# A change to a kernel

A Trainium2 kernel in Tile. Each change is traced through the code before it is run; then its result is given, and at the end why.

## The inputs

From the reference program:

~~~python
D_MODEL = 1024
BATCH = 1
SEQ = 512
DEPTH = 1
CHUNK = 64
Q_BLOCK = 128
GLA_HEADS = 4
GLA_DK = 64
GLA_DV = 128
GLA_LOWRANK = 16
GLA_TAU = 16.0
FOX_HEADS = 8
FOX_HD = 64
D_FF = 2816
CONV_W = 3
EPS = 1e-6
GLA_WIDTH = GLA_HEADS * GLA_DV
FOX_WIDTH = FOX_HEADS * FOX_HD
IN_SPLITS = (GLA_HEADS * GLA_DK, GLA_HEADS * GLA_DK, GLA_WIDTH, GLA_WIDTH, GLA_LOWRANK,
             FOX_WIDTH, FOX_WIDTH, FOX_WIDTH, FOX_HEADS, D_MODEL, D_MODEL)
IN_COLS = sum(IN_SPLITS)
IN_OFFSETS = tuple(int(v) for v in np.cumsum(IN_SPLITS)[:-1])
kernel_name = 'hybrid_gla_fox_convffn_block'
_drawn_inputs = setup_inputs
def setup_inputs(seed: int = 0) -> dict:
    key = jax.random.key(seed)
    ks = jax.random.split(key, 20)
    L = DEPTH
    nrm = jax.random.normal
    return {
        'x': nrm(ks[0], (BATCH, SEQ, D_MODEL), jnp.float32),
        'norm_mix_g': 1.0 + 0.02 * nrm(ks[1], (L, D_MODEL), jnp.float32),
        'w_in': nrm(ks[2], (L, D_MODEL, IN_COLS), jnp.float32) * D_MODEL ** -0.5,
        'gla_alpha_w2': nrm(ks[3], (L, GLA_LOWRANK, GLA_HEADS * GLA_DK), jnp.float32) * GLA_LOWRANK ** -0.5,
        'gla_alpha_b': 0.1 * nrm(ks[4], (L, GLA_HEADS * GLA_DK), jnp.float32),
        'gla_out_norm_g': 1.0 + 0.02 * nrm(ks[5], (L, GLA_WIDTH), jnp.float32),
        'fox_forget_b': 3.0 + nrm(ks[6], (L, FOX_HEADS), jnp.float32),
        'fox_q_norm_g': 1.0 + 0.02 * nrm(ks[7], (L, FOX_HD), jnp.float32),
        'fox_k_norm_g': 1.0 + 0.02 * nrm(ks[8], (L, FOX_HD), jnp.float32),
        'gate_b': 0.1 * nrm(ks[9], (L, 2, D_MODEL), jnp.float32),
        'w_gla_branch': nrm(ks[10], (L, GLA_WIDTH, D_MODEL), jnp.float32) * GLA_WIDTH ** -0.5,
        'w_fox_branch': nrm(ks[11], (L, FOX_WIDTH, D_MODEL), jnp.float32) * FOX_WIDTH ** -0.5,
        'w_out': nrm(ks[12], (L, D_MODEL, D_MODEL), jnp.float32) * D_MODEL ** -0.5,
        'norm_ffn_g': 1.0 + 0.02 * nrm(ks[13], (L, D_MODEL), jnp.float32),
        'w_up': nrm(ks[14], (L, D_MODEL, 2 * D_FF), jnp.float32) * D_MODEL ** -0.5,
        'conv_w': nrm(ks[15], (L, CONV_W, D_FF), jnp.float32) * CONV_W ** -0.5,
        'conv_b': 0.02 * nrm(ks[16], (L, D_FF), jnp.float32),
        'w_down': nrm(ks[17], (L, D_FF, D_MODEL), jnp.float32) * D_FF ** -0.5,
        'norm_final_g': 1.0 + 0.02 * nrm(ks[18], (D_MODEL,), jnp.float32),
    }
def setup_inputs(seed=0):
    import zlib
    import numpy as np
    out = dict(_drawn_inputs(seed))
    spreads = {}
    factors = {'norm_mix_g': 3.38,
     'gla_alpha_b': 3.805,
     'gla_out_norm_g': 8.0,
     'fox_q_norm_g': 8.0,
     'fox_k_norm_g': 8.0,
     'gate_b': 3.737,
     'norm_ffn_g': 11.284,
     'conv_b': 16.702,
     'norm_final_g': 8.444}
    for name, (base, spread) in spreads.items():
        noise = np.random.default_rng([zlib.crc32(name.encode()), seed]).standard_normal(out[name].shape)
        drawn = base * np.exp(spread * noise) if base else spread * noise
        out[name] = __import__('jax').numpy.asarray(drawn.astype(out[name].dtype))
    for name, factor in factors.items():
        out[name] = (out[name] * factor).astype(out[name].dtype)
    return out
~~~

## The kernel

This version passes the check below. Parts that the changes do not touch are left out, as marked.

~~~python
from contextlib import ExitStack
from itertools import islice
import concourse.bass as bass
import concourse.tile as tile
from concourse import mybir
from concourse._compat import with_exitstack
from concourse.masks import make_identity
F32 = mybir.dt.float32
F32R = mybir.dt.float32r
BF16 = mybir.dt.bfloat16
I32 = mybir.dt.int32
AF = mybir.ActivationFunctionType
ALU = mybir.AluOpType
AX = mybir.AxisListType
PSUM = bass.MemoryType.PSUM
P = 128
T = 512
NT = T // P
D = 1024
KD = D // P
DFF = 2816
NF = DFF // P
CH = 64
NC = T // CH
GH, GDK, GDV, GLR = 4, 64, 128, 16
FH, FD = 8, 64
EPS = 1e-6
TAU = 16.0
C_MIX, C_FFN, C_AB, C_OG, C_GB, C_CW, C_CB, C_FB, C_QG, C_KG = 0, 8, 16, 18, 22, 38, 104, 126, 127, 128
NPP = 129
H = T // 2
KB = NF // 2
# ... lines 33 to 39 stand in the diff
WF = 4 * P + 64
NRAW = 2
NW = 3
NCL = 2
NSS = (NF - NCL) // 2
SLOT = {1: -1, 5: 0, 3: 2, 2: 4, 6: 5, 7: 8, 4: 10}
EARLY = (6, 7)
COPY_AT = [10 + i for i in range(24)]
ADD_AT = [32 + i if i < 10 else 42 + (i - 10) * 20 // 14 for i in range(24)]
OUT = (1, 5, 2, 3, 6, 7, 4)
HELD = (3, 4)
OSUM = (1, 3)
PAIR = ((5, 0), (5, 1), (1, 0), (1, 1), (3, 0), (3, 1), (6, 0), (6, 1), (2, 0), (7, 0), (7, 1), (2, 1), (4, 0), (4, 1))
def c_of_piece(i):
    order = []
    for c in range(-GAHEAD, KD):
        order += ([None] if c + GAHEAD < KD else []) + ([c] if c >= 0 else [])
# ... lines 57 to 60 left out
def hybrid_kernel(ctx: ExitStack, tc, xT, xt, wp, wu, wd, wf, pp, aw2, fing, out):
    nc = tc.nc
    mm = nc.tensor.matmul
    cpool = ctx.enter_context(tc.tile_pool(name="cpool", bufs=1))
    wpool = ctx.enter_context(tc.tile_pool(name="wpool", bufs=1))
    banks_of = {}
    es_ps = [None]
    def psum(**tags):
# ... lines 69 to 71 left out
        for tag, bufs in tags.items():
            banks_of[tag] = es_ps[0].enter_context(
                tc.tile_pool(name="ps_" + tag, bufs=bufs, space=PSUM, reuse_waits="tile")
            )
    def bank(tag):
        return banks_of[tag].tile([P, 512], F32, tag=tag, name="ps_" + tag)
    def pmm():
        return bank("mm")
    def pax():
        return bank("ax")
    ctx.callback(lambda: es_ps[0].close())
    psum(mm=4, ax=4)
# ... lines 84 to 88 left out
    def parts_at(at, found, todo):
        parts = [(i, b, slice(j * 1024, min((j + 1) * 1024, KB * 512))) for i, b in todo for j in range(NPB)]
        for n, part in zip(at, parts):
            found.setdefault(n, []).append(part)
# ... lines 93 to 96 left out
    recipes += [(w, None, 1024, "raw" if i < 2 else "rawz") for i, w in enumerate(wps[:8])]
    at_pair = {}
    for p, r in PAIR:
        k11, k21, k12, k22 = (wps[i + r] for i in (12, 14, 8, 10))
        new, before, place = {
            1: (k11, None, "rawz"), 2: (k21, None, "rawz"), 3: (k22, None, "rawp"), 7: (k12, 3, None),
            5: (k12, None, "raw"), 6: (k22, 5, None), 4: (k21, 6, None),
        }[p]
        at_pair[p, r] = len(recipes)
        recipes.append((new, at_pair[before, r] if before else None, 1024, place))
# ... lines 107 to 110 left out
    def fresh(w):
        nonlocal rotation
        recipes.append((w, None, 1024, "raw" if rotation % 4 > 1 else "rawz"))
        rotation += 1
    at_branch = {}
    for i, w in enumerate(wps[16:n_out]):
# ... lines 117 to 123 left out
    for p in OUT[1:]:
        for r in range(2):
# ... lines 126 to 130 left out
            recipes.append((new[r], at_out[before, r] if before else None, 1024, place))
    recipes += [(w, None, 1024, "raw" if i > 1 else "rawz") for i, w in enumerate(wps[n_out + 8 :])]
    steps = sorted((7 * g + at, g, p) for g in range(NSS) for p, at in SLOT.items())
    steps = [(g, p) for _, g, p in steps]
# ... lines 135 to 140 left out
    for b in down_blocks:
        for i in range(NPB):
            m = min(1024, KB * 512 - i * 1024)
            last_pieces.append((b[:, i * 1024 : i * 1024 + m], None, m, last_places[len(last_pieces) % 6]))
    NP = len(recipes) + len(steps) + len(last_pieces)
    at_last = []
    for g, p in steps:
        u11, u12, u21, u22 = (wu[i][:, g * 1024 : (g + 1) * 1024] for i in range(4))
        new, before, place = {
            1: (u11, None, "raw"), 2: (u21, None, "raw"), 3: (u22, None, place_of(g, 1)), 7: (u12, 3, None),
            5: (u12, None, place_of(g, 0)), 6: (u22, 5, None), 4: (u21, 6, None),
        }[p]
        at_step[g, p] = len(recipes)
        recipes.append((new, at_step[g, before] if before else None, 1024, place))
        if g == NSS - 1 and p in EARLY:
            at_last.append(len(recipes))
            recipes.append(last_pieces[len(at_last) - 1])
    for r in last_pieces[len(at_last) :]:
        at_last.append(len(recipes))
        recipes.append(r)
    then = {}
    def behind(n, *what):
        then.setdefault(n, []).append(what)
    for r in range(2):
        behind(KD + 1, "load", at_pair[5, r])
        behind(KD + 3 + r, "sum", at_pair[5, r], at_pair[1, r])
        for p, q in ((5, 6), (3, 7), (6, 4)):
            behind(at_pair[p, r], "add", at_pair[q, r])
        for p, q in ((5, 6), (3, 7), (6, 4)):
            behind(at_out[p, r], "add", at_out[q, r])
        behind(at_branch[OSUM[0] + r], "load", at_out[5, r])
        behind(at_branch[OSUM[1] + r], "sum", at_out[5, r], at_out[1, r])
    for g in range(NSS):
        for p, q in ((5, 6), (3, 7), (6, 4)):
            behind(at_step[g, p], "add", at_step[g, q])
        if g + 1 < NSS:
            if g > 0:
                behind(at_step[g, 2], "first sum", at_step[g + 1, 5], at_step[g + 1, 1])
# ... lines 179 to 186 left out
    for n, i in zip(freed, at_last):
# ... lines 188 to 191 left out
    def load_raw(n):
        new, _, m, place = recipes[n]
# ... lines 194 to 200 left out
    def first_sum(n, other, after):
        for i in range(4):
            c = slice(i * 256, (i + 1) * 256)
# ... lines 204 to 209 left out
    def split_next():
# ... lines 211 to 214 left out
        if n in spare:
            hi, lo = spare[n]()
        else:
            hi = wpool.tile([P, 1024], F32R, tag="wh", name="wh", bufs=NW)
            lo = wpool.tile([P, 1024], F32R, tag="wl", name="wl", bufs=NW)
        if n < KD:
            if n > 0:
                nc.scalar.copy(out=hi[:, :WF], in_=raw)
            else:
                first_copy.append(nc.vector.tensor_copy(out=hi[:, :WF], in_=raw))
            nc.vector.tensor_sub(out=lo[:, :512], in0=raw[:, :512], in1=hi[:, :512].bitcast(F32))
            nc.vector.tensor_sub(out=hi[:, WF : WF + 64], in0=raw[:, 512:WF], in1=hi[:, 512:WF].bitcast(F32))
        else:
            nc.scalar.copy(out=hi[:, :m], in_=raw[:, :m])
            nc.vector.tensor_sub(out=lo[:, :m], in0=raw[:, :m], in1=hi[:, :m].bitcast(F32))
        splits.append((hi, lo))
        for what, i, *other in then.get(n, ()):
            if what == "load":
                load_raw(i)
            elif what == "add":
                raws[i] = raw
                added[:] = [nc.gpsimd.dma_start(raw, recipes[i][0], accum_op=ALU.add)]
            elif what == "sum":
                dma_behind(lo, raws[i], recipes[other[0]][0], accum_op=ALU.add)
            else:
                first_sum(i, *other, after=added[0])
        for i, b, c in adds_at.get(n, ()):
            dma_behind(lo, wsum[i][:, c], b[:, c], accum_op=ALU.add)
    def dma_behind(lo, out, in_, **k):
        now = nc.gpsimd.tensor_copy(out=tick, in_=lo[:, 0:1].bitcast(F32))
# ... lines 245 to 258 left out
    def mm3(ps, ah, al, bh, bl, start, stop, **k):
        mm(ps, lhsT=ah, rhs=bh, start=start, stop=False, **k)
        mm(ps, lhsT=ah, rhs=bl, start=False, stop=False, **k)
        mm(ps, lhsT=al, rhs=bh, start=False, stop=stop, **k)
    def feature_tile(ps, w, xh, xl, w0=0, nk=KD, m=P):
# ... lines 264 to 267 left out
    def token_group(xh, xl, done, n_pieces=4, per=2):
        banks = []
        last = n_pieces * per - 1
# ... lines 271 to 293 left out
        for _ in range(3):
# ... lines 295 to 300 left out
    for _ in range(NWARM):
        mm(warm, lhsT=zeros[:, :P], rhs=zeros, start=True, stop=True)
    warm1 = cpool.tile([P, 2], F32, name="warm1")
    nc.scalar.activation(out=warm1, in_=zeros[:, :2], func=AF.Square)
    ident = cpool.tile([P, P], F32, name="ident")
# ... lines 306 to 312 left out
    def col(c, rows=P):
# ... lines 314 to 328 left out
        ps = pax()
        for tt in range(NT):
# ... lines 331 to 334 left out
    def spread_rms(dst_t, dst_b):
        ps = pax()
        for tt in range(NT):
            last = mm(
# ... lines 339 to 344 left out
    def fill(n=1 << 30):
        while n > 0 and work:
            try:
                next(work[0])
                n -= 1
            except StopIteration:
                work.pop(0)
# ... lines 352 to 359 left out
    zpool = es_z.enter_context(tc.tile_pool(name="zpool", bufs=1, side="right"))
# ... lines 361 to 373 left out
    gpool = raw_pools["rawp"] = es_g.enter_context(tc.tile_pool(name="gpool", bufs=1))
# ... lines 375 to 380 left out
    first = [pmm(), pmm(), pmm(), pmm(), pax()]
# ... lines 382 to 395 left out
    for k in range(KD):
        nc.scalar.activation(out=xh[k], in_=xrs[k], func=AF.Copy, scale=col(C_MIX + k))
        split_next()
        with tc.issue_after(first_copy[0].ins):
            nc.vector.scalar_tensor_tensor(
                out=xl[k], in0=xrs[k], scalar=col(C_MIX + k), in1=xh[k].bitcast(F32),
                op0=ALU.mult, op1=ALU.subtract,
# ... lines 403 to 405 left out
        else:
            sq = gpool.tile([P, T], F32, tag="sq", name="sq", bufs=2)
            nc.scalar.activation(out=sq, in_=xrs[k], func=AF.Square)
# ... lines 409 to 426 left out
    nc.vector.scalar_tensor_tensor(
        out=gqs, in0=col(C_QG), scalar=FD ** -0.5, in1=col(C_KG), op0=ALU.mult, op1=ALU.mult
    )
    vg = gpool.tile([P, NT, 512], F32, name="vg")
    last_v = []
    def put_v(tt, ps):
        last_v[:] = [nc.scalar.activation(out=vg[:, tt, :], in_=ps, func=AF.Copy, scale=rt[:, tt : tt + 1])]
# ... lines 434 to 438 left out
    nc.scalar.copy(out=fgl, in_=first[4][64:112])
    nc.vector.tensor_add(out=fg, in0=first[4][:48], in1=fgl)
# ... lines 441 to 446 left out
    for ps, dst in zip(first, (kg[:, 0, :], kg[:, 1, :], qg[:, 0, :], qg[:, 1, :])):
        nc.vector.tensor_mul(out=dst, in0=ps, in1=rb)
    fill(4)
# ... lines 450 to 452 left out
    ft, fm = ft8[:FH], fm8[:FH]
    for j in range(2):
        pz = pax()
        mm(pz, lhsT=aw2s[:, j * P : (j + 1) * P], rhs=gls, start=True, stop=True)
        nc.scalar.activation(out=tz[:, j, :], in_=pz, func=AF.Abs, bias=col(C_AB + j))
        nc.vector.tensor_scalar(
            out=mz[:, j, :], in0=pz, scalar1=col(C_AB + j), scalar2=0.0, op0=ALU.add, op1=ALU.min
        )
    nc.scalar.activation(out=ft, in_=fg[:FH], func=AF.Abs, bias=col(C_FB, FH))
    nc.vector.tensor_scalar(out=fm, in0=fg[:FH], scalar1=col(C_FB, FH), scalar2=0.0, op0=ALU.add, op1=ALU.min)
    nc.scalar.activation(out=tz, in_=tz, func=AF.Exp, scale=-1.0)
    nc.scalar.activation(out=ft, in_=ft, func=AF.Exp, scale=-1.0)
    nc.scalar.activation(out=tz, in_=tz, func=AF.Ln, bias=1.0)
    nc.scalar.activation(out=ft, in_=ft, func=AF.Ln, bias=1.0)
    nc.vector.tensor_sub(out=mz, in0=mz, in1=tz)
    bz = tz
    nc.vector.tensor_tensor_scan(
        out=bz.rearrange("p a b -> p (a b)"), data0=rmask, data1=mz.rearrange("p a b -> p (a b)"),
        initial=0.0, op0=ALU.mult, op1=ALU.add,
    )
    nc.vector.tensor_sub(out=ft, in0=ft, in1=fm)
    nc.vector.tensor_tensor_scan(
        out=fm, data0=ones[:FH, 0:1].broadcast_to([FH, T]), data1=ft, initial=0.0, op0=ALU.mult, op1=ALU.add,
    )
    nc.sync.dma_start(nct, fm)
    cbs = {}
    def load_cb(h, qb):
        n = (qb + 1) * P
        cb = cbs[h, qb] = qpool.tile([P, n], F32, tag=f"cb{qb}", name=f"cb{qb}", bufs=2)
        nc.sync.dma_start(cb, nct[h : h + 1, :n].broadcast_to([P, n]))
        with tc.issue_after(last_k.ins):
            nc.gpsimd.tensor_add(out=cb[:, n - P :], in0=cb[:, n - P :], in1=negm)
    e1 = gpool.tile([P, 2, T], F32, name="e1")
    e2 = gpool.tile([P, 2, T], F32, tag="e2", name="e2")
    dec = gpool.tile([P, 2 * NC], F32, name="dec")
    bzc = bz.rearrange("p a (n l) -> p (a n) l", l=CH)
    mzc = mz.rearrange("p a (n l) -> p (a n) l", l=CH)
    nc.vector.tensor_sub(out=mzc, in0=bzc[:, :, CH - 1 : CH].broadcast_to([P, 2 * NC, CH]), in1=bzc)
    nc.scalar.activation(out=e1, in_=bz, func=AF.Exp, scale=1.0 / TAU)
    nc.scalar.activation(out=e2, in_=bz, func=AF.Exp, scale=-1.0 / TAU)
    nc.scalar.activation(out=dec.unsqueeze(2), in_=bzc[:, :, CH - 1 : CH], func=AF.Exp, scale=1.0 / TAU)
    e3 = mz
    nc.scalar.activation(out=e3, in_=mz, func=AF.Exp, scale=1.0 / TAU)
    fill()
# ... lines 497 to 499 left out
    ke = e2
    nc.vector.scalar_tensor_tensor(out=e1, in0=qg, scalar=GDK ** -0.5, in1=e1, op0=ALU.mult, op1=ALU.mult)
    qe = e1
    nrt = gpool.tile([P, NT], F32, name="nrt")
    nc.vector.tensor_scalar_mul(out=nrt, in0=rt, scalar1=-1.0)
    def squares(dst, ssq, tt):
        sq = gpool.tile([P, 512], F32, tag="fsq", name="fsq", bufs=1)
        nc.scalar.activation(out=sq, in_=dst[:, tt, :], func=AF.Square)
        nc.vector.tensor_reduce(
            out=ssq[:, tt, :], in_=sq.rearrange("p (h d) -> p h d", d=FD), axis=AX.X, op=ALU.add
        )
    def qk_norm(dst, ssq, tts):
        n = len(tts) * FH
        rq = gpool.tile([P, NT * FH], F32, tag="rq", name="rq", bufs=2)[:, :n]
        rsqrt_mean(rq, ssq[:, tts[0] : tts[-1] + 1].rearrange("p a b -> p (a b)"), n, 1.0 / FD, gpool, f"rq{n}")
        for i, tt in enumerate(tts):
            d3 = dst[:, tt, :].rearrange("p (h d) -> p h d", d=FD)
            nc.vector.tensor_mul(
                out=d3, in0=d3, in1=rq[:, i * FH : (i + 1) * FH].unsqueeze(2).broadcast_to([P, FH, FD])
            )
    def fox_q():
        ssq = gpool.tile([P, NT, FH], F32, name="qssq")
        def done(tt, ps):
            nc.scalar.activation(out=qf[:, tt, :], in_=ps, func=AF.Copy, scale=rt[:, tt : tt + 1])
            squares(qf, ssq, tt)
        yield from token_group(xh, xl, done)
        qk_norm(qf, ssq, range(NT))
    for k in range(KD):
        with tc.issue_after(last_v[0].ins):
            nc.scalar.activation(out=xrs[k], in_=xrs[k], func=AF.Copy, scale=col(C_MIX + k))
# ... lines 530 to 532 left out
    def pair_sums(u, after):
        with tc.issue_after(after.ins):
# ... lines 535 to 537 left out
            else:
                for out, a, b in ((h11, h22, h11), (h12, h12, h11)):
                    nc.vector.scalar_tensor_tensor(
                        out=out, in0=a, scalar=-1.0, in1=b, op0=ALU.mult, op1=ALU.subtract
                    )
    low = []
    def pair_split(p, after, tag, tag_low=None):
        hi = gpool.tile([P, K2, H], F32R, tag=tag, name="h" + tag)
        if tag_low is not None:
            lo = gpool.tile([P, K2, H], F32R, tag=tag_low, name="l" + tag_low)
        else:
# ... lines 549 to 551 left out
            lo = low.pop()
        nc.scalar.copy(out=hi, in_=sources[p])
        with tc.issue_after(after.ins):
            nc.vector.tensor_sub(out=lo, in0=sources[p], in1=hi.bitcast(F32))
        pair_ops[p] = (hi, lo)
    def pair_operand(p, k, t):
# ... lines 558 to 560 left out
        t = slice(i * H + t.start, i * H + t.stop)
        return xh[j * K2 + k][:, t], xl[j * K2 + k][:, t]
    def fox_kv():
        ssq = gpool.tile([P, NT, FH], F32, name="kssq")
        banks = {}
        for p, r in PAIR:
# ... lines 567 to 569 left out
            for t2 in range(2):
                if r == 0 and new:
                    banks.setdefault(name, []).append(pmm())
                ps = banks[name][t2]
                t = slice(t2 * P, (t2 + 1) * P)
                for j in range(2):
                    c = slice(j * 512, (j + 1) * 512)
# ... lines 577 to 581 left out
                if r == 1:
                    pair_done(p, t2, ps, ssq)
                yield
    def pair_done(p, t2, ps, ssq):
        def scaled(out, tt):
            nc.scalar.activation(out=out, in_=ps, func=AF.Copy, scale=rt[:, tt : tt + 1])
        def minus(tt):
            nc.vector.scalar_tensor_tensor(
                out=kf[:, tt], in0=ps, scalar=nrt[:, tt : tt + 1], in1=kf[:, tt], op0=ALU.mult, op1=ALU.subtract
            )
            squares(kf, ssq, tt)
            if t2 == 1:
                qk_norm(kf, ssq, range(tt - 1, tt + 1))
# ... lines 595 to 609 left out
    for qb in range(NT):
        for h in range(2):
            load_cb(h, qb)
    work += [fox_q(), fox_kv()]
    fill(4)
    kdt = gpool.tile([P, NT, 2, P], F32, name="kdt")
    for j in range(2):
        pt = pax()
        for tt in range(NT):
            nc.tensor.transpose(pt[:, tt * P : (tt + 1) * P], kd[:, j, tt * P : (tt + 1) * P], ident)
        nc.scalar.copy(out=kdt[:, :, j, :], in_=pt.rearrange("p (t c) -> p t c", c=P))
    prev = gpool.tile([P, 2, NC, GDV], F32, name="prev")
    nc.gpsimd.memset(prev[:, :, 0, :], 0.0)
    scs = []
    for i in range(4):
        tag = ("ft", "fm", "sc2", "sc3")[i]
        sc = gpool.tile([P, 4, P], F32, tag=tag, name=tag)
# ... lines 627 to 669 stand in the diff
    def normalise(u, obs):
        for par in range(2):
            on = gpool.tile([P, 4, GDV], F32, tag="sq", name="on", bufs=2)
            nc.vector.tensor_mul(
                out=on, in0=obs[par].rearrange("p (a v) -> p a v", v=GDV),
                in1=rg[:, u * 8 + par * 4 : u * 8 + par * 4 + 4].unsqueeze(2).broadcast_to([P, 4, GDV]),
            )
            fill(4)
            pt = pax()
            for a in range(4):
                nc.tensor.transpose(pt[:, a * P : (a + 1) * P], on[:, a, :], ident)
            for j in range(2):
                nc.scalar.copy(
# ... lines 683 to 723 stand in the diff
    opool = es_z.enter_context(tc.tile_pool(name="opool", bufs=1, side="right", reuse_waits="tile"))
    oth, otl = ([opool.tile([P, T], F32R, tag="ot", name=f"ot{c}{i}", bufs=2 * GH) for i in range(GH)] for c in "hl")
    fpool = es_f.enter_context(tc.tile_pool(name="fpool", bufs=1, reuse_waits="tile"))
    gtpool = es_z.enter_context(tc.tile_pool(name="gtpool", bufs=1, side="right", reuse_waits="tile"))
    zrs = [gtpool.tile([P, 2 * T], F32, tag="zr", name="zr", bufs=2) for _ in range(GH // 2)]
    zr = [zrs[i // 2][:, i % 2 * T : (i % 2 + 1) * T] for i in range(GH)]
    raw_pools["zr"] = gtpool
    zg = [gtpool.tile([P, T], F32, tag="zg", name=f"zg{i}", bufs=KD) for i in range(KD)]
    def gate_tile(z):
        ps = pmm()
        wh, wl = piece()
        for k in range(KD):
            c = slice(k * P, (k + 1) * P)
            mm3(ps, wh[:, c], wl[:, c], xh[k], xl[k], k == 0, k == KD - 1)
            yield
        nc.vector.tensor_mul(out=z, in0=ps, in1=rb)
    gates = [gate_tile(z) for z in zr + zg]
    psum(mm=2, lg=2, pt=2, po=2)
    qk, vs = {}, {}
    def prepare_k(pair):
        pk = bank("mm" if pair else "po")
        for tt in range(NT):
            nc.tensor.transpose(pk[:, tt * P : (tt + 1) * P], kf[:, tt, pair * P : (pair + 1) * P], ident)
        kh, kl = (fpool.tile([P, T], F32R, tag=tag, name=tag, bufs=2) for tag in ("kh", "kl"))
        nc.scalar.copy(out=kh, in_=pk)
        nc.vector.tensor_sub(out=kl, in0=pk, in1=kh.bitcast(F32))
        qk[pair] = [kh, kl]
        yield
    def prepare_q(pair):
        pq = bank("mm" if pair else "pt")
        for tt in range(NT):
            nc.tensor.transpose(pq[:, tt * P : (tt + 1) * P], qf[:, tt, pair * P : (pair + 1) * P], ident)
        qh, ql = (fpool.tile([P, T], F32R, tag=tag, name=tag, bufs=2) for tag in ("qh", "ql"))
        nc.scalar.activation(out=qh, in_=pq, func=AF.Copy, scale=gqs)
        nc.vector.scalar_tensor_tensor(
            out=ql, in0=pq, scalar=gqs, in1=qh.bitcast(F32), op0=ALU.mult, op1=ALU.subtract
        )
        qk[pair] += [qh, ql]
        yield
    def prepare_v(h):
        hd = slice(h * FD, (h + 1) * FD)
        v2 = vs[h] = fpool.tile([P, NT, 2, FD], F32R, tag="v2", name="v2", bufs=2)
        nc.scalar.copy(out=v2[:, :, 0, :], in_=vf[:, :, hd])
# ... lines 767 to 809 stand in the diff
    def values(h, half):
        ph, pl = pts.pop((h, half))
        v2 = vs[h]
        if half == 0:
            po[h] = bank("po")
        nk = 2 * half + 2
        for kb in range(nk):
# ... lines 817 to 830 stand in the diff
            prepare_v(h + 2)
# ... lines 832 to 838 stand in the diff
        work += [prepare_k(pair), gates[2 * pair - 1], prepare_q(pair), gates[2 * pair]]
    work += gates[FH - 1 :]
    fill(6)
# ... lines 842 to 862 stand in the diff
    es_f.close()
    es_q.close()
    x2pool = ctx.enter_context(tc.tile_pool(name="x2pool", bufs=1, reuse_waits="tile"))
    held_place = x2pool.tile([P, 2 * KB * H], F32R, tag="act2", name="held")
    for r in range(2):
        spare[at_out[1, r]] = lambda r=r: tuple(
            held_place[:, (2 * r + i) * 1024 : (2 * r + i + 1) * 1024] for i in range(2)
        )
    x2d = dpool.tile([P, NT, D], F32, name="x2d")
    es_b = ExitStack()
    bpool = es_b.enter_context(tc.tile_pool(name="bpool", bufs=1, reuse_waits="tile"))
    ogh = [bpool.tile([P, T], F32R, name=f"ogh{i}") for i in range(GH)]
    ogl = []
    def operand(n, m=H, halves="hl"):
        ts = [bpool.tile([P, KD // 2, m], F32R, name=f"o{c}{n}") for c in halves]
        return [[t[:, k] for k in range(KD // 2)] for t in ts]
    o1, o7, o3, o65, o24 = operand(1), operand(7), operand(3), operand(65, T), operand(24, T, "h")
    o24.append([])
# ... lines 881 to 884 left out
    def minus_sum(out, a, b):
        nc.vector.scalar_tensor_tensor(out=out, in0=a, scalar=-1.0, in1=b, op0=ALU.mult, op1=ALU.subtract)
# ... lines 887 to 889 left out
    for h in range(GH):
# ... lines 891 to 893 left out
        nc.vector.scalar_tensor_tensor(
            out=zr[h], in0=ogr[h], scalar=col(C_OG + h), in1=zr[h], op0=ALU.mult, op1=ALU.mult
        )
        nc.scalar.copy(out=ogh[h], in_=zr[h])
        ogl.append(zpool.tile([P, T], F32R, tag="og", name=f"ogl{h}", bufs=GH))
# ... lines 899 to 901 left out
    for c in range(-GAHEAD, KD):
        if c + GAHEAD < KD:
            zf[c + GAHEAD] = bpool.tile([P, T], F32, tag="zf", name="zf", bufs=GAHEAD + 1)
            for _ in gate_tile(zf[c + GAHEAD]):
# ... lines 906 to 910 left out
        feature_tile(pg, w, ogh, ogl, nk=GH)
        pf = pmm()
        feature_tile(pf, w, oth, otl, w0=GH, nk=GH)
        z = zf[c]
        sigmoid(zg[c], zg[c], bias=col(C_GB + c))
        last_sigmoid = sigmoid(z, z, bias=col(C_GB + KD + c))
# ... lines 917 to 925 left out
        else:
# ... lines 927 to 935 left out
            o24[1].append(gtpool.tile([P, T], F32R, tag="zg", name=f"ol{c}", bufs=KD))
            halve(o24, k, z)
        if c in HELD:
            held.append(piece())
    x2 = [[opool.tile([P, T], F32, tag="ot", name="x2t", bufs=2 * GH) for _ in range(2)] for _ in range(NT)]
    for tt, j in ((2, 1), (3, 1), (0, 0), (1, 0), (2, 0), (3, 0), (0, 1), (1, 1)):
# ... lines 942 to 944 left out
    ssq = cpool.tile([P, NT, 2], F32, name="ssq")
    def out_product(p, accs, rs=(0, 1), first=True):
        (oh, ol), t0 = oops[p]
        for r in rs:
            wh, wl = held[r] if p == 1 else piece()
            for t2 in range(2):
                t = slice(t0 + t2 * P, t0 + (t2 + 1) * P)
                for j in range(2):
                    k = 2 * r + j
                    c = slice(j * 512, (j + 1) * 512)
                    mm3(
                        accs[t2], oh[k][:, t], ol[k][:, t], wh[:, c], wl[:, c], first and k == 0, k == KD // 2 - 1,
                        skip_group_check=not first,
                    )
    def finish_block(i, j, accs, op):
        for t2 in range(2):
            x = x2[2 * i + t2][j]
            op(out=x, in0=x, in1=accs[t2])
            junk = bpool.tile([P, T], F32, tag="zf", name="junk", bufs=GAHEAD + 1)
            nc.scalar.activation(out=junk, in_=x, func=AF.Square, accum_out=ssq[:, 2 * i + t2, j : j + 1])
# ... lines 965 to 969 left out
    def transpose_half(i):
        t = slice(i * H, (i + 1) * H)
        for k in range(0, KD // 2, 2):
            pt = pax()
            for a in range(2):
                for t2 in range(2):
                    nc.tensor.transpose(
                        pt[:, (2 * a + t2) * P : (2 * a + t2 + 1) * P], x2[2 * i + t2][0][:, (k + a) * P : (k + a + 1) * P],
                        ident,
                    )
            for a in range(2):
                nc.scalar.activation(
                    out=xs[:, k + a, t], in_=pt[:, a * H : (a + 1) * H], func=AF.Copy, scale=col(C_FFN + k + a)
# ... lines 983 to 987 left out
    def transpose_later(i):
        for k in range(KD // 2, KD):
            if i == 0:
                later_banks.append(pax())
            pt = later_banks[k - KD // 2]
            for tt in range(2 * i, 2 * i + 2):
                c = (k - KD // 2) * P
                nc.tensor.transpose(pt[:, tt * P : (tt + 1) * P], x2[tt][1][:, c : c + P], ident)
            if i == 1:
                nc.scalar.activation(out=xs[:, k], in_=pt, func=AF.Copy, scale=col(C_FFN + k))
# ... lines 998 to 1000 left out
        for t2 in range(2):
# ... lines 1002 to 1006 left out
    for t2 in range(2):
        ox.append(bpool.tile([P, T], F32, tag="sg", name="ox", bufs=2))
# ... lines 1009 to 1011 left out
    for t2 in range(2):
        nc.vector.tensor_add(out=x2[t2][0], in0=x2[t2][0], in1=ox[t2])
    minus(1, 1, accz)
    accx = [pax(), pax()]
    out_product(2, accx)
    finish_block(0, 0, accx, nc.vector.tensor_add)
    out_product(3, accz, first=False)
    minus(0, 1, accz)
    out_product(6, accy, first=False)
    finish_block(0, 1, accy, nc.vector.tensor_sub)
    transpose_half(0)
    out_product(7, accy, first=False)
    finish_block(1, 1, accy, nc.vector.tensor_sub)
    transpose_later(0)
    out_product(4, accy, rs=(0,), first=False)
    transpose_later(1)
    out_product(4, accy, rs=(1,), first=False)
    finish_block(1, 0, accy, nc.vector.tensor_add)
    plain = []
    def plain_products(banks, ws, ks, k0=0, k1=KD - 1):
        for k in ks:
            c = slice(k * P, (k + 1) * P)
            for ps, (wh, wl) in zip(banks, ws):
                mm3(ps, wh[:, c], wl[:, c], x2h[k], x2l[k], k == k0, k == k1)
    plain_banks = [(pmm(), pmm()) for _ in range(NCL)]
    plain.append(plain_banks.pop())
# ... lines 1038 to 1044 left out
    npool = ctx.enter_context(tc.tile_pool(name="npool", bufs=1, reuse_waits="tile"))
    rawx_pool.append(npool)
# ... lines 1047 to 1049 left out
    for g in range(2):
        n = at_step[g, 5]
        nc.gpsimd.dma_start(raws[n], recipes[at_step[g, 1]][0], accum_op=ALU.add)
    s2 = cpool.tile([P, NT], F32, name="ssq2")
    nc.vector.tensor_reduce(out=s2, in_=ssq, axis=AX.X, op=ALU.add)
    rsqrt_mean(rt, s2, NT, 1.0 / D, cpool, "r1")
# ... lines 1056 to 1062 left out
    xops = {
        p: tuple(x.rearrange("p (k t) -> p k t", t=H) for x in pl) for p, pl in zip((1, 5, 3, 2, 6, 7, 4), places2)
    }
    x11, x12, x21, x22 = (xs[:, j * KH : (j + 1) * KH, i * H : (i + 1) * H] for i in range(2) for j in range(2))
    def split_x(p, src, after=None):
        with tc.issue_after(after[0].ins) if after else ExitStack():
            hi = nc.scalar.copy(out=xops[p][0], in_=src)
        with tc.issue_after(after[1].ins) if after else ExitStack():
            lo = nc.vector.tensor_sub(out=xops[p][1], in0=src, in1=xops[p][0].bitcast(F32))
        return hi, lo
# ... lines 1073 to 1164 left out
    def down(ps, p, piece_no, ws, t2, c0=0, n=512, first=True):
# ... lines 1166 to 1182 left out
        for t2 in range(2):
            down(acc1[t2], 0, i, ws, t2)
    st_of = {}
    for n, (g, p) in enumerate(steps):
# ... lines 1187 to 1191 left out
        first = name not in st
        if first:
            st[name] = (pax if name == "x" or g == 0 and name == "y" else pmm)()
        ps = st[name]
# ... lines 1196 to 1206 left out
        elif p == 4:
            t0 = st["t0"]
            if f // KB == (f + 1) // KB:
                parts = [(f // KB, slice(f % KB, f % KB + 2), slice(0, 2))]
            else:
                parts = [((f + i) // KB, slice((f + i) % KB, (f + i) % KB + 1), slice(i, i + 1)) for i in range(2)]
# ... lines 1213 to 1237 left out
    def residual(ps, tt, c0, n, end=False, op=nc.vector.tensor_add):
# ... lines 1239 to 1241 left out
        junk = npool.tile([P, 2, T], F32, tag="t0", name="t0")[:, 0]
# ... lines 1243 to 1249 left out
        if tt in sums:
# ... lines 1251 to 1260 left out
        nc.vector.reciprocal(out=t, in_=v)
# ... lines 1262 to 1266 left out
    sums = {}
# ... lines 1268 to 1275 left out
    def add(ps, t2, i, j, op=nc.vector.tensor_sub, c=slice(0, 512)):
        x3 = x2t[:, 2 * i + t2, j * 512 : (j + 1) * 512][:, c]
        op(out=x3, in0=x3, in1=ps[:, c])
    operands = (a11, s1, s2, a12, s3, s4, a22)
    def product(p, accs, first=True):
# ... lines 1281 to 1291 left out
    for t2 in range(2):
# ... lines 1293 to 1295 left out
    for t2 in range(2):
        add(acc2[t2], t2, 1, 1)
    product(2, acc1, first=False)
    for t2 in range(2):
# ... lines 1300 to 1302 left out
    for t2 in range(2):
        residual(acc3[t2], t2, 0, 512)
    product(4, acc1, first=False)
    for t2 in range(2):
        residual(acc1[t2], 2 + t2, 512, 512, op=nc.vector.tensor_sub)
    product(5, acc2, first=False)
    for t2 in range(2):
# ... lines 1310 to 1315 left out
        for t2 in range(2):
            for ps, c0, n, first in groups[t2]:
                down(ps, 6, i, ws, t2, c0, n, first=first)
    last = [piece() for _ in range(NTAIL)]
    for t2 in range(2):
        for ps, c0, n, first in groups[t2]:
# ... lines 1322 to 1336 left out
    ps = []
# ... lines 1338 to 1403 left out
~~~

## The check

Each version is built for the chip and then run in the instruction-level simulator with its race detector on. The run must end, and the outputs must be finite and agree with the reference within bounds. A version can fail by a data race, a semaphore race, a deadlock, NaN or inf, wrong values, a read of memory that it has not written, or a refusal by the build. The simulator fills memory that was never written with NaN and refuses most reads of bytes that still belong to an earlier tile. Tile gives a tile its slot at its first write; tiles of one tag take their slots in the order in which the code first writes them, while other ready work may be reordered; a deadlock over slots is found when the kernel is built. The race detector takes semaphore waits and drains, with what follows from them, as order. Queue order serves between TensorE's matmuls and transposes, except in the row-tile case below; on another engine it does not order a compute instruction's write after an earlier compute instruction's read, whatever the distance. It also counts as data races, when nothing orders them, two engines on one PSUM bank and 32-partition quadrant, reads included; two matmuls from different row tiles of one tiling mode into one bank and quadrant; and two Pool instructions in which different Q7 cores both read or both write the same 16 partitions, the cores being counted from each operand's start partition. A wait on an engine's compute instruction covers its earlier compute instructions. Most reads of SBUF or PSUM bytes last written under another tensor's name are refused, padding included.

## Change 1, to the kernel above

~~~diff
--- before.py
+++ after.py
@@ -33,7 +33,8 @@
 NPB = (KB + 1) // 2
 NTAIL = 5
 NSPARE = 4
-FILL = ((3, 2, 2), (2, 2, 2), (2, 2, 1), (2, 2, 2))
+QBS = ((0, 1), (2,), (3,))
+FILL = ((3, 3, 2), (3, 3, 2), (3, 3, 2))
 QSTEP = 8
 GAHEAD = 2
 NWARM = 9
@@ -627,43 +628,46 @@
         nc.gpsimd.memset(sc, 0.0)
         scs.append(sc)
     gmi = gmask.bitcast(I32).unsqueeze(1).broadcast_to([P, 4, P])
+    fill(1)
+    psc = [pax() for _ in range(4)]
+    for tt in range(NT):
+        for j in range(2):
+            t = slice(tt * P, (tt + 1) * P)
+            c = slice((2 * (tt % 2) + j) * P, (2 * (tt % 2) + j + 1) * P)
+            for par in range(2):
+                r = slice(par * CH, (par + 1) * CH)
+                mm(psc[tt // 2 * 2 + par][:, c], lhsT=ke[r, j, t], rhs=qe[r, j, t], start=True, stop=True)
+    fill(4)
+    for sc, ps in zip(scs, psc):
+        last_dve = nc.vector.copy_predicated(sc, gmi, ps.rearrange("p (a l) -> p a l", l=P))
     for u in range(2):
-        psc = [pax(), pax()]
-        for t2 in range(2):
-            for j in range(2):
-                t = slice((2 * u + t2) * P, (2 * u + t2 + 1) * P)
-                c = slice((2 * t2 + j) * P, (2 * t2 + j + 1) * P)
-                for par in range(2):
-                    r = slice(par * CH, (par + 1) * CH)
-                    mm(psc[par][:, c], lhsT=ke[r, j, t], rhs=qe[r, j, t], start=True, stop=True)
-        fill(2)
-        for par in range(2):
-            last_dve = nc.vector.copy_predicated(scs[2 * u + par], gmi, psc[par].rearrange("p (a l) -> p a l", l=P))
         pair_sums(u, last_dve)
     pair_split(5, last_dve, "tz", "mz")
+    pkv = [pax() for _ in range(NT)]
+    def chunk_kv(c, j):
+        i = 2 * (c // 2 % 2) + j
+        return pkv[c // 4 * 2 + c % 2][:, i * GDV : (i + 1) * GDV]
     for tt in range(NT):
-        cps = range(2 if tt < NT - 1 else 1)
-        pkv = [pax() for _ in cps]
         for j in range(2):
             for par in range(2):
-                for cp in cps:
-                    r = slice(cp * CH, (cp + 1) * CH)
+                for c in range(2 * tt, min(2 * tt + 2, NC - 1)):
+                    r = slice(c % 2 * CH, (c % 2 + 1) * CH)
                     mm(
-                        pkv[cp][par * CH : (par + 1) * CH, j * GDV : (j + 1) * GDV],
+                        chunk_kv(c, j)[par * CH : (par + 1) * CH],
                         lhsT=kdt[r, tt, j, par * CH : (par + 1) * CH],
                         rhs=vg[r, tt, (2 * j + par) * GDV : (2 * j + par + 1) * GDV],
                         start=True, stop=True,
                     )
-        fill(3)
-        for cp in cps:
-            c = 2 * tt + cp
+    for tt in range(NT):
+        fill(2)
+        for c in range(2 * tt, min(2 * tt + 2, NC - 1)):
             for j in range(2):
                 if c == 0:
-                    last_dve = nc.vector.tensor_copy(out=prev[:, j, 1, :], in_=pkv[cp][:, j * GDV : (j + 1) * GDV])
+                    last_dve = nc.vector.tensor_copy(out=prev[:, j, 1, :], in_=chunk_kv(c, j))
                 else:
                     last_dve = nc.vector.scalar_tensor_tensor(
                         out=prev[:, j, c + 1, :], in0=prev[:, j, c, :], scalar=dec[:, j * NC + c : j * NC + c + 1],
-                        in1=pkv[cp][:, j * GDV : (j + 1) * GDV], op0=ALU.mult, op1=ALU.add,
+                        in1=chunk_kv(c, j), op0=ALU.mult, op1=ALU.add,
                     )
         if tt < NT - 1:
             pair_split((3, 6, 7)[tt], last_dve, ("qg", "kg", "fgs")[tt], ("e2", None, None)[tt])
@@ -683,41 +687,40 @@
                     out=ogr[2 * j + par][:, 2 * u * P : 2 * (u + 1) * P].rearrange("p (t l) -> p t l", l=P),
                     in_=pt.rearrange("p (t j l) -> p t j l", j=2, l=P)[:, :, j, :],
                 )
-    finish = []
     gssq = gpool.tile([P, 2, 2, 2, 2], F32, name="gssq")
+    obs = [[pax(), pax()] for _ in range(2)]
+    quarters = [(t2, j, slice((2 * t2 + j) * GDV, (2 * t2 + j + 1) * GDV)) for t2 in range(2) for j in range(2)]
     for u in range(2):
-        ssq = gssq[:, u]
-        obs = [pax(), pax()]
-        quarters = [(t2, j, slice((2 * t2 + j) * GDV, (2 * t2 + j + 1) * GDV)) for t2 in range(2) for j in range(2)]
         for par in range(2):
             for t2, j, c in quarters:
                 h = 2 * j + par
                 mm(
-                    obs[par][:, c], lhsT=scs[2 * u + par][:, 2 * t2 + j, :],
+                    obs[u][par][:, c], lhsT=scs[2 * u + par][:, 2 * t2 + j, :],
                     rhs=vg[:, 2 * u + t2, h * GDV : (h + 1) * GDV],
                     start=(t2 == j == 0), stop=False, skip_group_check=True,
                 )
+    for u in range(2):
         for t2, j, c in quarters:
             for par in range(2):
                 r = slice(par * CH, (par + 1) * CH)
                 for cp in range(2):
                     ck = 2 * (2 * u + t2) + cp
                     mm(
-                        obs[par][cp * CH : (cp + 1) * CH, c], lhsT=qe[r, j, ck * CH : (ck + 1) * CH],
+                        obs[u][par][cp * CH : (cp + 1) * CH, c], lhsT=qe[r, j, ck * CH : (ck + 1) * CH],
                         rhs=prev[r, j, ck, :], start=False, stop=True, skip_group_check=True,
                     )
+    for u in range(2):
         for par in range(2):
             for t2, j, c in quarters:
                 junk = gpool.tile([P, GDV], F32, tag="gjunk", name="gjunk", bufs=2)
                 nc.scalar.activation(
-                    out=junk, in_=obs[par][:, c], func=AF.Square, accum_out=ssq[:, par, t2, j : j + 1]
+                    out=junk, in_=obs[u][par][:, c], func=AF.Square, accum_out=gssq[:, u, par, t2, j : j + 1]
                 )
         fill(4)
-        finish.append((u, obs))
     rg = gpool.tile([P, 16], F32, name="rg")
     rsqrt_mean(rg, gssq.rearrange("p u a b c -> p (u a b c)"), 16, 1.0 / GDV, gpool, "rg")
-    for u, obs in finish:
-        normalise(u, obs)
+    for u in range(2):
+        normalise(u, obs[u])
     fill()
     es_g.close()
     es_f = ExitStack()
@@ -767,43 +770,60 @@
         nc.gpsimd.tensor_sub(out=v2[:, :, 1, :], in0=vf[:, :, hd], in1=v2[:, :, 0, :].bitcast(F32))
     last_copy = []
     probs, pts, po = {}, {}, {}
-    def logits(pair, qb):
+    def logits(pair, qbs):
         kh, kl, qh, ql = qk[pair]
-        n = (qb + 1) * P
-        q = slice(qb * P, n)
         rows = [slice(i * FD, (i + 1) * FD) for i in range(2)]
         lgs = [bank("lg") for _ in range(2)]
-        for j, (a, b) in enumerate(((qh, kh), (ql, kh), (qh, kl))):
-            for lg, r in zip(lgs, rows):
-                mm(lg[:, :n], lhsT=a[r, q], rhs=b[r, :n], start=(j == 0), stop=(j == 2))
+        for qb in qbs:
+            n = (qb + 1) * P
+            q = slice(qb * P, n)
+            for j, (a, b) in enumerate(((qh, kh), (ql, kh), (qh, kl))):
+                for lg, r in zip(lgs, rows):
+                    mm(lg[:, place_of_q(qb)], lhsT=a[r, q], rhs=b[r, :n], start=(j == 0), stop=(j == 2))
         for i, lg in enumerate(lgs):
             h = 2 * pair + i
-            pr = fpool.tile([P, T], F32, tag="pr", name="pr", bufs=4)
-            nm = fpool.tile([P, 1], F32, tag="nm", name="nm", bufs=4)
-            nc.vector.tensor_tensor_reduce(
-                out=pr[:, :n], in0=lg[:, :n], in1=cbs.pop((h, qb)), scale=-1.0, scalar=3e38,
-                op0=ALU.add, op1=ALU.min, accum_out=nm,
+            pr = probs[h, qbs] = fpool.tile([P, T], F32, tag="pr", name="pr", bufs=4)
+            for qb in qbs:
+                p = pr[:, place_of_q(qb)]
+                nm = fpool.tile([P, 1], F32, tag="nm", name="nm", bufs=4)
+                nc.vector.tensor_tensor_reduce(
+                    out=p, in0=lg[:, place_of_q(qb)], in1=cbs.pop((h, qb)), scale=-1.0, scalar=3e38,
+                    op0=ALU.add, op1=ALU.min, accum_out=nm,
+                )
+                rs = fpool.tile([P, 1], F32, tag="rs", name="rs", bufs=4)
+                nc.scalar.activation(out=p, in_=p, func=AF.Exp, scale=-1.0, bias=nm, accum_out=rs)
+                nc.vector.reciprocal(out=rs, in_=rs)
+                nc.scalar.activation(out=p, in_=p, func=AF.Copy, scale=rs)
+                if h + 2 < FH:
+                    load_cb(h + 2, qb)
+    def place_of_q(qb):
+        a = P if qb == 1 else 0
+        return slice(a, a + (qb + 1) * P)
+    def transposed(h, qbs):
+        pr = probs.pop((h, qbs))
+        pt = bank("pt")
+        half = qbs[0] // 2
+        parts = []
+        for kb in range(qbs[-1] + 1):
+            for qb in qbs:
+                if kb <= qb:
+                    c = place_of_q(qb).start + kb * P
+                    nc.tensor.transpose(pt[:, len(parts) * P : (len(parts) + 1) * P], pr[:, c : c + P], ident)
+                    parts.append((kb, qb))
+        m = 2 * half + 2
+        if qbs[0] % 2 == 0:
+            pts[h, half] = [
+                fpool.tile([P, 3 * P if half == 0 else m * 2 * P], F32R, tag=f"{tag}{half}", name=tag, bufs=2)
+                for tag in ("ph", "pl")
+            ]
+        ph, pl = pts[h, half]
+        pt3 = pt[:, : len(parts) * P]
+        if half == 1:
+            pt3 = pt3.rearrange("p (a q) -> p a q", q=P)
+            ph, pl = (
+                t.rearrange("p (a q) -> p a q", q=2 * P)[:, : len(parts), qbs[0] % 2 * P : (qbs[0] % 2 + 1) * P]
+                for t in (ph, pl)
             )
-            rs = fpool.tile([P, 1], F32, tag="rs", name="rs", bufs=4)
-            nc.scalar.activation(out=pr[:, :n], in_=pr[:, :n], func=AF.Exp, scale=-1.0, bias=nm, accum_out=rs)
-            nc.vector.reciprocal(out=rs, in_=rs)
-            nc.scalar.activation(out=pr[:, :n], in_=pr[:, :n], func=AF.Copy, scale=rs)
-            probs[h, qb] = pr
-            if h + 2 < FH:
-                load_cb(h + 2, qb)
-    def transposed(h, qb):
-        pr = probs.pop((h, qb))
-        pt = bank("pt")
-        for kb in range(qb + 1):
-            c = slice(kb * P, (kb + 1) * P)
-            nc.tensor.transpose(pt[:, c], pr[:, c], ident)
-        half, odd = qb // 2, qb % 2
-        if odd == 0:
-            pts[h, half] = [
-                fpool.tile([P, 2 * half + 2, 2 * P], F32R, tag=f"{tag}{half}", name=tag, bufs=2) for tag in ("ph", "pl")
-            ]
-        ph, pl = (t[:, : qb + 1, odd * P : (odd + 1) * P] for t in pts[h, half])
-        pt3 = pt.rearrange("p (a q) -> p a q", q=P)[:, : qb + 1, :]
         last_copy[:] = [nc.scalar.copy(out=ph, in_=pt3)]
         nc.vector.tensor_sub(out=pl, in0=pt3, in1=ph.bitcast(F32))
     oo = {}
@@ -817,14 +837,16 @@
             w = v2[:, kb, :, :].rearrange("p a d -> p (a d)")
             lo = P if kb == nk - 1 else 0
             q = slice(half * 2 * P + lo, (half + 1) * 2 * P)
-            mm(po[h][:, q], lhsT=w, rhs=ph[:, kb, lo:], start=(kb == 0), stop=False)
-            mm(po[h][:, q], lhsT=w, rhs=pl[:, kb, lo:], start=False, stop=(kb == nk - 1))
+            first = kb * 2 * P + (lo if half == 1 else 0)
+            c = slice(first, first + 2 * P - lo)
+            mm(po[h][:, q], lhsT=w, rhs=ph[:, c], start=(kb == 0), stop=False)
+            mm(po[h][:, q], lhsT=w, rhs=pl[:, c], start=False, stop=(kb == nk - 1))
         if half == 0:
             return
         i, pair = h % 2, h // 2
         if i == 0:
             oo[pair] = fpool.tile([P, T], F32, tag="oo", name="oo", bufs=1)
-        ol = fpool.tile([P, 4, 2 * P], F32, tag="ph1", name="ol", bufs=2).rearrange("p a q -> p (a q)")[:, :T]
+        ol = fpool.tile([P, 8 * P], F32, tag="ph1", name="ol", bufs=2)[:, :T]
         nc.scalar.copy(out=ol[:FD], in_=po[h][FD:P, :])
         nc.vector.tensor_add(out=oo[pair][i * FD : (i + 1) * FD, :], in0=po[h][:FD, :], in1=ol[:FD])
         if h + 2 < FH:
@@ -832,7 +854,7 @@
     def split_values(pair):
         nc.scalar.copy(out=oth[pair], in_=oo[pair])
         nc.vector.tensor_sub(out=otl[pair], in0=oo[pair], in1=oth[pair].bitcast(F32))
-    steps_a = [(pair, qb) for pair in range(FH // 2) for qb in range(NT)]
+    steps_a = [(pair, qbs) for pair in range(FH // 2) for qbs in QBS]
     work += [islice(gates[0], 4), prepare_k(0), prepare_q(0), gates[0]]
     work += [gates[1], prepare_k(1), islice(gates[2], QSTEP), prepare_q(1), gates[2]]
     for pair in range(2, FH // 2):
@@ -842,21 +864,21 @@
     for h in range(2):
         prepare_v(h)
     fill(3)
+    NG = len(QBS)
     for i in range(len(steps_a) + 2):
-        last = None
         if i < len(steps_a):
             logits(*steps_a[i])
-            fill(FILL[i % NT][0])
+            fill(FILL[i % NG][0])
         for j in range(2):
             if 0 <= i - 1 < len(steps_a):
                 transposed(2 * steps_a[i - 1][0] + j, steps_a[i - 1][1])
-                fill(FILL[i % NT][1 + j])
-        if i >= 2 and steps_a[i - 2][1] % 2 == 1:
-            pair, qb = steps_a[i - 2]
+                fill(FILL[i % NG][1 + j])
+        if i >= 2 and steps_a[i - 2][1][-1] % 2 == 1:
+            pair, qbs = steps_a[i - 2]
             for j in range(2):
-                values(2 * pair + j, qb // 2)
-        if i > NT and i % NT == 2:
-            split_values(i // NT - 1)
+                values(2 * pair + j, qbs[-1] // 2)
+        if i > NG and i % NG == 2:
+            split_values(i // NG - 1)
     split_values(FH // 2 - 1)
     fill()
     psum(mm=4, ax=4)
~~~

### Trace

1. Hunks in order.
- Constants: `QBS = ((0, 1), (2,), (3,))`, `FILL` becomes 3 rows.
- GLA scores: four `ax` banks `psc` at once; `pkv` four `ax` banks addressed through `chunk_kv`; fill counts move.
- GLA output: `obs` four `ax` banks at once, loops split.
- `logits`: query blocks 0 and 1 share one `lg` bank and one `pr` tile; `place_of_q`. `transposed`: `ph0`/`pl0` become [P, 384], `ph1`/`pl1` flat [P, 1024].
- `values`: flat column index `c`; `ol` flat.
- `steps_a` over `QBS`; main loop with period `NG` = 3.

2. `psc`. The pool is `psum(mm=4, ax=4)`. Bank `tt // 2 * 2 + par`, columns `2*(tt%2)+j`: tt=0 gives banks 0,1, quarters 0,1; tt=1 quarters 2,3; tt=3 banks 2,3, quarters 2,3. `scs[2u+par]` pairs with `psc[2u+par]` through `zip`. Each matmul is single with `start=True, stop=True`, so clearing of bits loses no data. Row tile 0 writes only even banks, row tile 64 only odd banks: no shared bank.

3. Do four live `ax` tiles starve? The last earlier `ax` users are the two `pt` for `kdt`, read by `nc.scalar.copy`, which needs nothing later. The `fill(4)` between write and `copy_predicated` runs steps of the work list `[fox_q(), fox_kv()]`; `fox_kv` takes `pmm()`. The bank allocation in `token_group` is left out. The readers of `psc` need only `sc`, `gmi` and the bank, so the slots free.

4. Fill budget. Old: 4, then 2+2, so 8 before the last `pair_sums`, 6 before the first. New: 4+1+4 = 9 before both. PAIR opens with products 5 and 1; `pair_split(5)` must be traced before the first `fox_kv` step. `token_group` has `n_pieces=4, per=2`; its yield lines are left out. Old count before `pair_split(5)` was 8, new is 9. Whether the ninth step enters `fox_kv` depends on the unseen yield count; four pieces times tiles suggests more steps, which the printed lines do not settle. After it, old: 3 fills before `pair_split(3)` (total 11), 14 before 6, 17 before 7. New: 11, 13, 15. The splits come at the same count or earlier, and total 17 against 20 after the loop. Steps of `fox_kv` run two per PAIR entry, product 3 starting at step 9 of it. In the old code `pair_ops[5]` was missing until count 8, so `fox_q` has at least 8 steps; the ninth is the only open point. A missing key there would stop the build.

5. `pair_sums(0)` now comes 3 steps later than before, `pair_sums(1)` one later; both still precede `pair_split(5)`, which reads `sources[5]`. Data order between them is kept.

6. `chunk_kv`. c=0: bank 0, i=j; c=1: bank 1, i=j; c=2: bank 0, i=2+j; c=3: bank 1, i=2+j; c=4: bank 2; c=5: bank 3, i=j; c=6: bank 2, i=2+j. `range(6, min(8, 7))` gives c=6 only. Row tile is `c % 2`, bank parity is `c % 2`: each bank sees one row tile. All singles. Readers use `chunk_kv(c, j)` over 128 partitions, both `par` halves written. Bank 3 quarters 2,3 stay unwritten and unread. The `pkv` slots wait on `copy_predicated`; `pair_split(5)` goes to tags `tz`, `mz` as before. No cycle shows.

7. `obs`. All four are written before any read. They wait for `pkv` release, which needs the `prev` chain on VectorE; that chain reads `pkv`, `dec`, `prev` only. First phase: `start=(t2 == j == 0)` once per bank, other quarters overwrite on cleared bits, which the Trainium skill, PSUM — Partial Sum Buffer, gives as a working idiom for disjoint columns. Second phase adds with row tile `par` into `obs[u][par]`: one row tile per bank. `normalise` needs a fifth `ax` tile `pt`; in the old code both `u` banks were also live until `normalise`, and `pt` follows the `tensor_mul` that releases `obs[0][0]`, after the Square reads and `rg`. The slot frees from that multiply.

8. `logits` with (0,1). qb=0 uses columns 0:128, qb=1 uses 128:384, widths equal to n. Both groups share a bank: qb=0's three matmuls finish in TensorE order before qb=1's `start`, which clears bits and not data, so columns 0:128 survive. Each `lg` holds one row tile. Reads come after all matmuls. `in1=cbs.pop((h, qb))` has width n, matching.

9. Slots `nm`, `rs` with `bufs=4`: four per (0,1) step; each is freed by ScalarE ops in the same step. `pr` with 4 slots: two per step, freed by `transposed` one iteration later. Tag `cb{qb}` with 2 slots: load for h+2 follows the read for h. Within one `pr`, Tile orders the VectorE and ScalarE accesses.

10. `transposed`, half 0: kb=0 gives (0,0) from column 0, (0,1) from 128; kb=1 gives (1,1) from 256. `pt3` is 384 wide, `ph` is [P, 384]; the operand passed is the whole tile, as `out=kh` is elsewhere. Half 1: qb=2 allocates, writes blocks 0..2, columns 0:128; qb=3 writes blocks 0..3, columns 128:256, with four parts filling 512.

11. `values`, half 0: kb=0, `c` = 0:256, q 0:256; kb=1, lo=128, first=256, `c` = 256:384, q 128:256. Half 1: kb=0..2 give 256-wide blocks; kb=3 gives first=896, `c` = 896:1024, written by qb=3. Block 3 columns 768:896 are never read. The flags are unchanged: half 1's `start` follows the finished half 0.

12. Main loop, 12 steps, i to 13. i=0 logits(0,(0,1)); i=1 transposed half 0; i=2 transposed (2,), values half 0; i=3 transposed (3,); i=4 transposed next pair half 0, values half 1 of pair 0; i=5 `split_values(0)`, transposed (2,) of pair 1. Splits at i=5, 8, 11 give pairs 0,1,2; values for pair p half 1 at 3p+4; i=13 pair 3, then the final split. `oo` with one slot: pair 1 writes at i=7, after the split at 5.

13. Tag `ph1`, two slots: heads 0,1 allocate at i=2. At i=4, `ol` for head 0 takes the slot freed by head 0's matmuls, `ol` for head 1 likewise. Next `ph1` at i=5 waits on the adds. `ph0`: pair 1 at i=4 after values at i=2. `po`: pair 1 at i=5 after release at i=4. `v2` for h+2 is prepared at i=4, read at i=5.

14. Work pacing: 8 fills per iteration; i=0 gives 3 only. Before logits of pair 1 at i=3: 6+3+3+8+8 = 28. Needed: 4+1+1+4 (rest of gate 0) +8+1+8+1 = 28. `qh` for pair 1 is appended before its yield at step 28: exactly enough. Then gate 2 has 0 steps left after 8; the listing for pair 2: 1+8+1 = 10, later +8. Before i=6: 52, needed 38. Pair 3 needs 38+8+10 = 56; before i=9: 76. Tag `kh` two slots: `prepare_k(2)` at step 29, in i=3, after pair 0's last logits at i=2. `prepare_k(3)` at step 47: fills reach 44 after i=4, 47 after logits of i=5, pair 1's last. `prepare_q(3)` at 56 is later. Both fit.

15. Weighing: no certain fault appears. The riskiest new access is the shared `lg` bank, closed by the `for qb in qbs` loop finishing each group before the next `start`. The open point is the ninth fill in step 4. The version should pass.

Verdict before the run: it passes the check (chance of passing: 80 in 100).

### Result

The version passed the check. It also gave the right result on a Trainium2 chip.

## Why change 1 passed

A near version failed with a data race:

~~~text
PsumBankConflict: PSUM bank conflict (core 0): PE WRITE(ps_ax_765) and the earlier PE WRITE(ps_ax_765) both use PSUM bank 4, partitions 0-31, and nothing orders them: the earlier instruction is PE instruction #315 and engine PE is only synchronized with PE instructions through #281. PSUM collision: two Tensor Engine matmuls from different row tiles (stationary operands at SBUF partitions 0 and 64, tiling mode 64x64) write the same PSUM bank quadrant (partitions 0-63 and 0-63) without ordering. The PE array runs different row tiles of one tiling mode concurrently; on trn2 this is NRT error 1004 (PSUM_COLLISION) at 4 or more fp32 columns per matmul and silently wrong sums at 1-2 columns.
[cut]
~~~

From that version to this one:

~~~diff
--- before.py
+++ after.py
@@ -646,5 +646,6 @@
     pkv = [pax() for _ in range(NT)]
     def chunk_kv(c, j):
-        return slice((2 * (c % 2) + j) * GDV, (2 * (c % 2) + j + 1) * GDV)
+        i = 2 * (c // 2 % 2) + j
+        return pkv[c // 4 * 2 + c % 2][:, i * GDV : (i + 1) * GDV]
     for tt in range(NT):
         for j in range(2):
@@ -653,5 +654,5 @@
                     r = slice(c % 2 * CH, (c % 2 + 1) * CH)
                     mm(
-                        pkv[tt][par * CH : (par + 1) * CH, chunk_kv(c, j)],
+                        chunk_kv(c, j)[par * CH : (par + 1) * CH],
                         lhsT=kdt[r, tt, j, par * CH : (par + 1) * CH],
                         rhs=vg[r, tt, (2 * j + par) * GDV : (2 * j + par + 1) * GDV],
@@ -663,9 +664,9 @@
             for j in range(2):
                 if c == 0:
-                    last_dve = nc.vector.tensor_copy(out=prev[:, j, 1, :], in_=pkv[tt][:, chunk_kv(c, j)])
+                    last_dve = nc.vector.tensor_copy(out=prev[:, j, 1, :], in_=chunk_kv(c, j))
                 else:
                     last_dve = nc.vector.scalar_tensor_tensor(
                         out=prev[:, j, c + 1, :], in0=prev[:, j, c, :], scalar=dec[:, j * NC + c : j * NC + c + 1],
-                        in1=pkv[tt][:, chunk_kv(c, j)], op0=ALU.mult, op1=ALU.add,
+                        in1=chunk_kv(c, j), op0=ALU.mult, op1=ALU.add,
                     )
         if tt < NT - 1:
~~~

The easiest place to break was the chunk key-value products, now issued for all four `tt` into four live `ax` banks. Each matmul takes `kdt[r, ...]` with `r = slice(c % 2 * CH, (c % 2 + 1) * CH)`, so even chunks use the row tile at SBUF partition 0 and odd chunks the one at 64. The Trainium skill, PSUM — Partial Sum Buffer, states that different row tiles may not access one bank at the same time and that software must keep them apart. The check likewise does not accept TensorE queue order across row tiles of one tiling mode in one bank and quadrant. The line `return pkv[c // 4 * 2 + c % 2][:, i * GDV : (i + 1) * GDV]` keeps the rule: chunks 0 and 2 go to `pkv[0]`, 1 and 3 to `pkv[1]`, 4 and 6 to `pkv[2]`, 5 to `pkv[3]`, so each bank has one row tile.

The near version wrote `pkv[tt][par * CH : (par + 1) * CH, chunk_kv(c, j)]`, putting chunks 0 and 1 into `pkv[0]`, on the same partitions 0-63 and in different columns, back to back. This matches the message: two PE writes to `ps_ax_765`, stationary operands at partitions 0 and 64, tiling mode 64x64. Only the `pkv` addressing differs between the two versions, so the pair is two of those chunk matmuls. Message and skill page agree.

The trace in hindsight. Step 6 decided it: "bank parity is `c % 2`: each bank sees one row tile". Step 15 ranked the shared `lg` bank as riskiest; the near version's fault lay in `pkv`. Step 14's "`prepare_k(3)` at step 47" holds on a recount: after 28, finished gate 2 adds 0, `prepare_k(2)` is 29, gate 3 runs 30-37, `prepare_q(2)` is 38, gate 4 runs 39-46, so 47 stands. Step 5's "3 steps later" holds too: 9 minus 6 is 3. Step 4 rested on the left-out yields of `token_group`, step 3 on its left-out bank allocation; the pass settles both.

To carry over. When several chunks' 64-row matmuls are packed into shared PSUM banks, check that the bank index follows the start partition of the stationary operand, so that no bank and quadrant receives writes from two row tiles; disjoint columns do not protect them.
